# A change to a kernel

A Trainium2 kernel in raw Bass. Each change is traced through the code before it is run; then its result is given, and at the end why.

## The inputs

From the reference program:

~~~python
D_MODEL = 1024
BATCH = 1
SEQ = 1024
DEPTH = 2
GRID_W = 64
CTX_LEN = 256
N_EVEN = (DEPTH + 1) // 2
N_ODD = DEPTH // 2
N_MOD = 6
EPS = 1e-6
POOL_WINDOWS = (2, 4, 8, 16)
N_POOL = 4
POOL_GROUP = 3 * D_MODEL // 16
POOL_WIDTH = N_POOL * POOL_GROUP
FOURIER_WIDTH = D_MODEL // 4
AB_WIDTH = POOL_WIDTH + FOURIER_WIDTH
HEAD_DIM = 64
N_Q_HEADS = D_MODEL // 128
N_KV_HEADS = N_Q_HEADS // 4
GQA_GROUP = N_Q_HEADS // N_KV_HEADS
WINDOW = 128
BLOCK = 128
ROPE_THETA = 10000.0
RWKV_HEADS = D_MODEL // 128
RWKV_WIDTH = RWKV_HEADS * HEAD_DIM
DECAY_LORA = 64
AAA_LORA = 64
GATE_LORA = 128
GN_EPS = 64e-5
ATT_WIDTH = N_Q_HEADS * HEAD_DIM
KV_WIDTH = N_KV_HEADS * HEAD_DIM
CD_SIZES = (ATT_WIDTH, KV_WIDTH, KV_WIDTH, 3 * RWKV_WIDTH, DECAY_LORA, AAA_LORA, GATE_LORA)
CD_WIDTH = 2560
CD_OUT = ATT_WIDTH + RWKV_WIDTH
D_FF = 2816
kernel_name = 'hybrid_pool_fourier_swa_rwkv7_dit'
~~~

The reference program's inputs, by name, type and shape:

~~~text
x: float32 [1, 1024, 1024]
c: float32 [1, 1024]
ctx: float32 [1, 256, 1024]
c_ctx: float32 [1024]
ada_w: float32 [2, 1024, 6144]
ada_b: float32 [2, 6144]
norm1: float32 [2, 1024]
norm2: float32 [2, 1024]
ffn_up: float32 [2, 1024, 5632]
ffn_conv: float32 [2, 3, 5632]
ffn_down: float32 [2, 2816, 1024]
ab_w_in: float32 [1, 1024, 1024]
pool_w: float32 [1, 4, 192, 192]
pool_scale: float32 [1, 768]
fourier_w: float32 [1, 256, 256]
ab_w_out: float32 [1, 1024, 1024]
cd_w_in: float32 [1, 1024, 2560]
q_norm: float32 [1, 64]
k_norm: float32 [1, 64]
attn_sink: float32 [1, 8]
rwkv_conv: float32 [1, 3, 1536]
rwkv_w0: float32 [1, 2, 512]
rwkv_w2: float32 [1, 2, 64, 512]
rwkv_a0: float32 [1, 2, 512]
rwkv_a2: float32 [1, 2, 64, 512]
rwkv_k_k: float32 [1, 512]
rwkv_k_a: float32 [1, 512]
rwkv_r_k: float32 [1, 8, 64]
rwkv_lnx_w: float32 [1, 512]
rwkv_lnx_b: float32 [1, 512]
rwkv_g_up: float32 [1, 128, 512]
cd_w_out: float32 [1, 1024, 1024]
~~~

## The kernel

This version passes the check below. Parts that the changes do not touch are left out, as marked.

~~~python
import numpy as np
import concourse.bass as bass
from concourse import mybir
ALU = mybir.AluOpType
ACT = mybir.ActivationFunctionType
AX = mybir.AxisListType
F32 = mybir.dt.float32
F32R = mybir.dt.float32r
P = 128
D = 1024
KT = D // P
SEQ = 1024
CTX = 256
NT = SEQ + CTX
# ... lines 15 to 27 left out
    def __init__(self, eng, sem, base=0):
        self.eng, self.sem, self.n, self.base = eng, sem, 0, base
# ... lines 30 to 33 left out
class Kernel:
    def __init__(self, nc, a, out):
# ... lines 36 to 42 left out
        self.raw = place("w_raw", [P, 2, KT * P], F32)
# ... lines 44 to 46 left out
        self.uhi = place("u_hi", [P, KT, NT], F32R)
        self.ulo = place("u_lo", [P, KT, NT], F32R)
# ... lines 49 to 65 left out
        self.ps = nc.psum_tensor("ps", [P, 2, 4, 512], F32).__enter__()
    def place(self, name, shape, dt, at=None):
# ... lines 68 to 72 left out
    def sem(self, name):
        sem = self.nc.alloc_semaphore(name)
        self.sems.append(sem)
        return sem
# ... lines 77 to 92 left out
class Weights:
    def __init__(self, K, name, dram, nblk):
        self.K, self.dram, self.nblk = K, dram, nblk
        self.loaded = [K.sem(f"{name}_w_loaded{s}") for s in range(2)]
        self.hi_done = K.sem(f"{name}_w_hi_done")
        self.split = K.sem(f"{name}_w_split")
    def load(self, sp):
        def pair(i, first):
            for s in range(2):
                if not first:
                    sp.wait_ge(self.split, 2 * i + s - 1)
                sp.dma_start(self.K.raw[:, s, :], self.dram[2 * i + s]).then_inc(self.loaded[s], 16)
# ... lines 105 to 107 left out
    def divide_one(self, pool, raw, slot, nth, turn, to=None):
        K = self.K
        hi, lo = to or (K.whi[:, slot, :], K.wlo[:, slot, :])
        pool.wait_ge(self.loaded[raw], 16 * (turn + 1))
        pool.tensor_tensor(hi, K.raw[:, raw, :], K.zero[:, 0:1].to_broadcast([P, KT * P]),
                           ALU.add).then_inc(self.hi_done, 1)
        pool.wait_ge(self.hi_done, nth + 1)
        pool.tensor_tensor(lo, K.raw[:, raw, :], hi, ALU.subtract).then_inc(self.split, 1)
def product(pe, K, slot, s, xhi, xlo, k, sub, cols, start, stop):
    mm = None
    w = slice(sub * P, (sub + 1) * P)
    for n, (wt, x) in enumerate([(K.whi, xhi), (K.whi, xlo), (K.wlo, xhi)]):
        for c, (at, width) in enumerate(cols):
            mm = pe.matmul(K.ps[:, slot, c, 0:width], wt[:, s, w], x[:, k, at:at + width],
                           start=start and n == 0, stop=stop and n == 2)
    return mm
def bank_cols(K, slot, cols=COLS):
# ... lines 125 to 130 stand in the diff
    for i in range(2):
        j = 2 * jj + i
        mm = pe.matmul(bank[32 * j:32 * j + 32, :], K.cond[:, k, :], piece[:, i * 512:(i + 1) * 512],
                       start=k == 0, stop=k == KT - 1)
    return mm
def ada_turn(pe, K, bank, row):
    for b in range(4):
        mm = pe.transpose(bank[:, b * P:(b + 1) * P], row[:, b * P:(b + 1) * P], K.eye[:, :])
    return mm
def ada_mods(dve, K, bank, quad):
    layer, t = quad // 3, 16 * (quad % 3)
    bias = K.S("ada_b")[:, layer * 48 + t:layer * 48 + t + 16]
    return dve.tensor_tensor(
        K.mod[:, layer, t:t + 16, :].rearrange("p (j b) c -> p j b c", j=4),
        bank.rearrange("p (b j x) -> p j b x", b=4, j=4)[:, :, :, 0:2],
        bias.rearrange("p (j b o) -> p j b o", j=4, o=1).to_broadcast([P, 4, 4, 2]), ALU.add)
def gains_of(dve, K, n, conds=(0, 1)):
    part = 1 if n % 2 == 0 else 4
    g = K.S("norm").rearrange("p (n k) -> p n k", n=4)
    for c in conds:
        ins = dve.scalar_tensor_tensor(K.gs[:, n, :, c], K.mod[:, n // 2, part * KT:(part + 1) * KT, c],
                                       1.0, g[:, n, :], ALU.add, ALU.mult)
    return ins
class NormStream:
    CHUNKS = [(0, 512, 0), (512, 512, 0), (1024, 256, 1)]
    POOL_KS = (2, 4, 6)
    RING = 4
    def __init__(self, K, n, at):
        self.K, self.n = K, n
        tag = f"ns{n}"
        self.acc = K.place(f"{tag}_acc", [P, NT], F32, at=at)
        self.sq = K.place(f"{tag}_sq", [P, 2, NT], F32, at=at + 5120)
# ... lines 163 to 165 left out
        (self.squared, self.acc_done, self.summed, self.root, self.inverted, self.spread, self.scaled, self.hi,
         self.u_out, self.lo_dve, self.lo_pool) = [K.sem(f"{tag}_{x}") for x in (
             "squared", "acc", "summed", "root", "inverted", "spread", "scaled", "hi", "u_out", "lo_dve", "lo_pool")]
    def bank(self, c):
        return self.K.ps[:, c % 2, 3, :]
    def gain(self, c, k):
        cond = self.CHUNKS[c][2]
        return self.K.gs[:, self.n, k, cond:cond + 1]
    def shift(self, c, k):
        return self.K.part(self.n // 2, 0 if self.n % 2 == 0 else 3, k, self.CHUNKS[c][2])
    def pooled(self, c, k):
# ... lines 177 to 196 stand in the diff
            mm = pe.matmul(self.bank(c)[:, i:i + 1], self.acc[:, at + i * P:at + (i + 1) * P], self.K.ones[:, 0:1],
                           start=True, stop=True)
        mm.then_inc(self.summed, 1)
    def act_root(self, act, c):
        at, w, _ = self.CHUNKS[c]
        act.wait_ge(self.summed, c + 1)
        act.activation(self.r[:, at // P:(at + w) // P], self.bank(c)[:, 0:w // P], ACT.Sqrt,
                       bias=self.K.epsc[:, 0:1], scale=1.0 / D).then_inc(self.root, 1)
    def dve_invert(self, dve, c):
        at, w, _ = self.CHUNKS[c]
        dve.wait_ge(self.root, c + 1)
        r = self.r[:, at // P:(at + w) // P]
        dve.reciprocal(r, r).then_inc(self.inverted, 1)
    def pe_spread(self, pe, c):
        at, w, _ = self.CHUNKS[c]
        pe.wait_ge(self.inverted, c + 1)
        for i in range(w // P):
            mm = pe.matmul(self.bank(c)[:, i * P:(i + 1) * P],
                           self.r[:, at // P + i:at // P + i + 1].to_broadcast([P, P]), self.K.eye[:, :],
                           start=True, stop=True)
        mm.then_inc(self.spread, 1)
    def dve_scale(self, dve, c, k):
        at, w, _ = self.CHUNKS[c]
        i = 8 * c + k
        dve.wait_ge(self.spread, c + 1)
        if i >= self.RING:
            cj, kj = divmod(i - self.RING, 8)
            if kj in self.POOL_KS:
                dve.wait_ge(self.u_out, self.pooled(cj, kj) + 1)
            else:
                dve.wait_ge(self.lo_dve, self.by_dve(cj, kj) + 1)
        dve.scalar_tensor_tensor(self.t[:, i % self.RING, 0:w], self.K.h[:, k, at:at + w], self.gain(c, k),
                                 self.bank(c)[:, 0:w], ALU.mult, ALU.mult).then_inc(self.scaled, 1)
    def act_hi(self, act, c, k):
        at, w, _ = self.CHUNKS[c]
        i = 8 * c + k
        act.wait_ge(self.scaled, i + 1)
        act.activation(self.K.uhi[:, k, at:at + w], self.t[:, i % self.RING, 0:w], ACT.Identity,
# ... lines 235 to 241 left out
    def dve_lo(self, dve, c, k):
        if k in self.POOL_KS:
            return
        at, w, _ = self.CHUNKS[c]
        i = 8 * c + k
        dve.wait_ge(self.hi, i + 1)
        dve.scalar_tensor_tensor(self.K.ulo[:, k, at:at + w], self.t[:, i % self.RING, 0:w], self.shift(c, k),
                                 self.K.uhi[:, k, at:at + w], ALU.add, ALU.subtract).then_inc(self.lo_dve, 1)
    def pool_lo(self, pool, c, k):
        at, w, _ = self.CHUNKS[c]
        q = self.pooled(c, k)
        pool.wait_ge(self.u_out, q + 1)
        pool.tensor_tensor(self.K.ulo[:, k, at:at + w], self.u[:, q % 2, 0:w], self.K.uhi[:, k, at:at + w],
                           ALU.subtract).then_inc(self.lo_pool, 1)
    def pe_ready(self, pe, c, k):
        if k in self.POOL_KS:
            pe.wait_ge(self.lo_pool, self.pooled(c, k) + 1)
        else:
            pe.wait_ge(self.lo_dve, self.by_dve(c, k) + 1)
def product_at(pe, K, slot, s, xhi, xlo, k, sub, c, at, width, start, stop):
    w = slice(sub * P, (sub + 1) * P)
    for n, (wt, x) in enumerate([(K.whi, xhi), (K.whi, xlo), (K.wlo, xhi)]):
        mm = pe.matmul(K.ps[:, slot, c, 0:width], wt[:, s, w], x[:, k, at:at + width],
                       start=start and n == 0, stop=stop and n == 2)
    return mm
class TokenNorm(NormStream):
    def __init__(self, K, n, n_chunks, added, t_at=None):
        self.K, self.n, self.added = K, n, added
# ... lines 270 to 273 left out
        self.sq = K.place(f"{tag}_sq", [P, 2, 512], F32, at=K.t_at + 2048)
# ... lines 275 to 277 left out
        (self.squared, self.acc_done, self.summed, self.root, self.inverted, self.spread, self.scaled, self.hi,
         self.u_out, self.lo_dve, self.lo_pool) = [K.sem(f"{tag}_{x}") for x in (
             "squared", "acc", "summed", "root", "inverted", "spread", "scaled", "hi", "u_out", "lo_dve", "lo_pool")]
    def act_square(self, act, c, m):
        at, w, _ = self.CHUNKS[c]
        act.wait_ge(self.added, KT * c + m + 1)
        if m == 0 and c >= 2:
            act.wait_ge(self.summed, c - 1)
        if m == 1 and c:
            act.wait_ge(self.acc_done, (KT - 1) * c)
        if m >= 3:
            act.wait_ge(self.acc_done, (KT - 1) * c + m - 2)
        to = self.accs[c % 2][:, 0:w] if m == 0 else self.sq[:, m % 2, 0:w]
        act.activation(to, self.K.h[:, m, at:at + w], ACT.Square).then_inc(self.squared, 1)
    def dve_acc(self, dve, c, m):
        w = self.CHUNKS[c][1]
        dve.wait_ge(self.squared, KT * c + m + 1)
        if m >= 2:
            dve.wait_ge(self.acc_done, (KT - 1) * c + m - 1)
        acc = self.accs[c % 2][:, 0:w]
        dve.tensor_tensor(acc, acc, self.sq[:, m % 2, 0:w], ALU.add).then_inc(self.acc_done, 1)
    def pe_sums(self, pe, c):
        w = self.CHUNKS[c][1]
        pe.wait_ge(self.acc_done, (KT - 1) * (c + 1))
        if c >= 2:
            pe.wait_ge(self.scaled, KT * (c - 1))
        for i in range(w // P):
            mm = pe.matmul(self.bank(c)[:, i:i + 1], self.accs[c % 2][:, i * P:(i + 1) * P], self.K.ones[:, 0:1],
                           start=True, stop=True)
        mm.then_inc(self.summed, 1)
    def steps(self, c, m):
        if c == 0 or m < 2:
            return []
        if self.CHUNKS[c][1] == 512:
# ... lines 312 to 315 left out
    def dve_step(self, dve, c, k):
        for i in ([0, 1] if k == 0 else []) + ([k + 2] if k + 2 < KT else []):
            self.dve_scale(dve, c, i)
        self.dve_lo(dve, c, k)
def start_phase(K):
    nc, a = K.nc, K.a
    K.za = K.place("za", [P, 6, PW], F32, at=K.s_at)
    K.zb = K.place("zb", [P, 2, NT], F32, at=K.s_at + 4 * 6 * PW)
    za = K.za
    norm = NormStream(K, 0, K.s_at)
    row = K.place("ada_row0", [P, 512], F32, at=K.s_at + 28672)
    mats = K.place("dft_mats", [P, 3, 2, 256], F32, at=K.s_at + 24 * PW)
    win = K.place("pool_win", [P, 2, SEQ + 16], F32, at=K.ring_at)
    K.dft_g = K.place("dft_g", [P, 2, 512], F32, at=K.ring_at + 8320)
    first = K.place("ada_first", [P, ADA_PIECES, 1024], F32, at=K.u_at)
    RING = 3
    spare = K.place("ada_ring_s", [P, 2, 1024], F32, at=K.s_at + 41728)
    ring = K.place("ada_ring", [P, 1, 1024], F32, at=K.ring_at + 12416)
    row2 = K.place("ada_row", [P, 512], F32, at=K.s_at + 24 * PW + 4 * NT)
    def piece_of(n):
        return spare[:, n % RING, :] if n % RING < 2 else ring[:, n % RING - 2, :]
    W = Weights(K, "abin", a["ab_in"], KT)
    small_in, x_in, first_in = K.sem("small_in"), [K.sem(f"x_in{k}") for k in range(KT)], [
        K.sem(f"ada_in{k}") for k in range(KT)]
    piece_in, piece_used = [K.sem(f"ada_piece_in{s}") for s in range(RING)], K.sem("ada_piece_used")
    consts, eye0, silu_done, cond0 = K.sem("consts"), K.sem("eye_zero"), K.sem("silu_done"), K.sem("cond_zero")
    rows_done, row_out, turned, mod_done, gains = [K.sem(f"ada_{x}") for x in (
        "rows", "row_out", "turned", "mods", "gains")]
    done, stored, zeroed = K.sem("abin_done"), K.sem("abin_stored"), K.sem("abin_zeroed")
    mats_in, g_done, g_out, win_own = [K.sem(x) for x in ("dft_mats_in", "dft_g_done", "dft_g_out", "pool_win_own")]
    windows = {0: [(0, 128, 2)], 1: [(0, 64, 2), (64, 128, 4)], 2: [(0, 128, 4)],
               3: [(0, 128, 8)], 4: [(0, 64, 8), (64, 128, 16)], 5: [(0, 128, 16)]}
    bursts = {(1, 7): 3}
    for m, ks in ((2, range(1, 8)), (3, (1, 2, 3, 5, 6, 7)), (4, (7,)), (5, range(1, 8)), (6, range(8))):
        for k in ks:
            bursts[m, k] = 1
    with nc.Block() as block:
        @block.sync
# ... lines 354 to 365 stand in the diff
                    sp.wait_ge(piece_used, n - RING + 1)
                sp.dma_start(piece_of(n), a["ada"][1 + n // 16, n % 16]).then_inc(piece_in[n % RING], 16)
            def weights(b):
                sp.wait_ge(W.split, b - 1)
                sp.dma_start(K.raw[:, b % 2, :], a["ab_in"][b]).then_inc(W.loaded[b % 2], 16)
# ... lines 371 to 380 left out
        def _(pool):
# ... lines 382 to 391 left out
            for n in range(2):
                W.divide_one(pool, n % 2, n % 3, n, n // 2)
            for c in range(3):
                for k in norm.POOL_KS:
                    norm.pool_lo(pool, c, k)
                if c == 0:
                    W.divide_one(pool, 0, 2, 2, 1)
            for n in range(3, KT):
                pool.wait_ge(done, n - 2)
                W.divide_one(pool, n % 2, n % 3, n, n // 2)
        @block.scalar
        def _(act):
            act.wait_ge(small_in, 16)
# ... lines 405 to 424 stand in the diff
                if m < 6:
                    act.copy(K.za[:, m, ZA_AT[0]:ZA_AT[0] + SEQ], z[:, 0:SEQ])
                    act.copy(K.za[:, m, ZA_AT[1]:ZA_AT[1] + CTX], z[:, SEQ:NT]).then_inc(stored, 1)
                else:
                    act.copy(K.zb[:, m - 6, :], z).then_inc(stored, 1)
            act.wait_ge(zeroed, 3)
            for m in range(KT):
                if m == 2:
                    for half in range(2):
                        act.wait_ge(g_done, half + 1)
                        act.copy(K.dft_g[:, half, :], K.ps[:, 1, 3, :]).then_inc(g_out, 1)
                evict(m)
                if m == 3:
                    act.wait_ge(piece_used, 16)
                    act.copy(row2[:, :], K.ps[:, 0, 3, :]).then_inc(row_out, 1)
                if m == 6:
                    act.wait_ge(piece_used, 32)
                    act.copy(row2[:, :], K.ps[:, 0, 3, :]).then_inc(row_out, 1)
# ... lines 443 to 452 stand in the diff
                mm = ada_piece(pe, K, K.ps[:, 0, 0, :], first[:, n, :], n)
# ... lines 454 to 459 stand in the diff
                    mm = ada_piece(pe, K, K.ps[:, 0, 3, :], piece_of(i), i % 16)
# ... lines 461 to 478 stand in the diff
                    for k in range(2):
                        mm = pe.matmul(K.ps[:, 1, 3, s * 256:(s + 1) * 256], mats[:, s, k, half * P:(half + 1) * P],
                                       mats[:, 2, k, :], start=k == 0, stop=k == 1)
                mm.then_inc(g_done, 1)
            n = burst(0, bursts[1, 7])
            for m in range(2, KT):
                pe.wait_ge(W.split, m + 1)
                pe.wait_ge(stored, m - 1)
                for k in range(KT):
                    mm = product(pe, K, m % 2, m % 3, K.uhi, K.ulo, k, k, COLS, k == 0, k == KT - 1)
# ... lines 489 to 495 left out
                    if m in (4, 7) and k == 5:
                        pe.wait_ge(row_out, 2 if m == 4 else 3)
# ... lines 498 to 500 left out
                            pe.wait_ge(mod_done, 2)
                        ada_turn(pe, K, K.ps[:, 1, 3, :], row2).then_inc(turned, 1)
                    if (m, k) in bursts:
                        n = burst(n, bursts[m, k])
# ... lines 505 to 529 stand in the diff
            dve.memset(K.za[:, :, 8 + SEQ:24 + SEQ], 0.0).then_inc(zeroed, 1)
            dve.memset(K.za[:, :, 24 + SEQ + CTX:PW], 0.0).then_inc(zeroed, 1)
            dve.tensor_tensor(K.eye2[:, :], K.eye[:, 0:64], K.eye[:, 64:128], ALU.add).then_inc(gains, 1)
            own = Chain(dve, win_own)
            edge = K.S("edge").rearrange("p (w s e) -> p w s e", w=4, s=2)
            dve.wait_ge(zeroed, 3)
            def pool_windows(t, p0, p1, w):
                wi = w.bit_length() - 2
                for at, size in zip(ZA_AT, (SEQ, CTX)):
                    cur, n, s, b = za[p0:p1, t, at - 8:at + size + 8], size + 16, 1, 0
                    while s < w:
                        n -= s
                        nxt = win[p0:p1, b, :]
                        own.link(dve.tensor_tensor(nxt[:, 0:n], cur[:, 0:n], cur[:, s:s + n], ALU.add))
# ... lines 544 to 561 left out
def add_gated(dve, K, layer, part, m, slot, segs):
    for c, (at, n) in enumerate(segs):
        ins = dve.scalar_tensor_tensor(K.h[:, m, at:at + n], bank_cols(K, slot)[:, at:at + n],
                                       K.part(layer, part, m, c), K.h[:, m, at:at + n], ALU.mult, ALU.add)
    return ins
class OutProduct:
    def __init__(self, K, tag, dram, layer, n_chunks, y_dram):
        self.K, self.dram, self.layer, self.y_dram = K, dram, layer, y_dram
        self.loaded = [K.sem(f"{tag}_w_loaded{s}") for s in range(2)]
        self.hi_done, self.split = K.sem(f"{tag}_w_hi_done"), K.sem(f"{tag}_w_split")
        self.done, self.added = K.sem(f"{tag}_tile_done"), K.sem(f"{tag}_added")
        self.norm = TokenNorm(K, 2 * layer + 1, n_chunks, self.added)
        self.chunks = self.norm.CHUNKS[0:n_chunks]
# ... lines 575 to 582 left out
    def weight(self, part, m, k):
        K = self.K
# ... lines 585 to 588 left out
        at = SEQ + (k % 2) * P
        return (K.uhi, K.ulo)[part][:, 4 * (m - 3 - self.n_side) + k // 2, at:at + P]
    def block(self, part, m):
        K = self.K
# ... lines 593 to 597 left out
        return (K.uhi, K.ulo)[part][:, i:i + 4, SEQ:NT]
# ... lines 599 to 601 left out
    def load(self, sp):
        for n, m in enumerate(range(self.ready, KT)):
            if n >= 2:
                sp.wait_ge(self.split, n - 1)
            sp.dma_start(self.K.raw[:, n % 2, :], self.dram[m]).then_inc(self.loaded[n % 2], 16)
        sp.wait_ge(self.split, KT - self.ready)
    def divide(self, pool):
        K = self.K
        for n, m in enumerate(range(self.ready, KT)):
            raw = K.raw[:, n % 2, :].rearrange("p (a b) -> p a b", a=4)
            hi, lo = self.block(0, m), self.block(1, m)
            pool.wait_ge(self.loaded[n % 2], 16 * (n // 2 + 1))
            pool.tensor_tensor(hi, raw, K.zero[:, 0:1].rearrange("p (a b) -> p a b", a=1).to_broadcast([P, 4, 256]),
                               ALU.add).then_inc(self.hi_done, 1)
            pool.wait_ge(self.hi_done, n + 1)
            pool.tensor_tensor(lo, raw, hi, ALU.subtract).then_inc(self.split, 1)
    def round_y(self, act, c, k):
        at, w, _ = self.chunks[c]
# ... lines 620 to 622 left out
        act.copy(self.K.uhi[:, k, x], self.y[k][:, x]).then_inc(self.y_hi, 1)
    def split_y(self, dve, c, k):
        K = self.K
        at, w, _ = self.chunks[c]
        x = slice(at, at + w)
        dve.wait_ge(self.y_hi, KT * c + k + 1)
        dve.tensor_tensor(K.ulo[:, k, x], self.y[k][:, x], K.uhi[:, k, x], ALU.subtract).then_inc(self.y_split, 1)
    def pe_tile(self, pe, c, m):
        K = self.K
        at, w, _ = self.chunks[c]
        if c == 0 and m >= self.ready:
            pe.wait_ge(self.split, m - self.ready + 1)
        if m >= 2:
            pe.wait_ge(self.added, KT * c + m - 1)
        for k in range(KT):
            if self.y_dram is not None and m == 0:
                pe.wait_ge(self.y_split, KT * c + k + 1)
            for n, (part, x) in enumerate([(0, K.uhi), (0, K.ulo), (1, K.uhi)]):
# ... lines 641 to 643 left out
    def pe(self, pe):
        for c in range(len(self.chunks)):
            for m in range(KT):
                self.pe_tile(pe, c, m)
                if c and m == 0:
                    self.norm.pe_sums(pe, c - 1)
                if c and m == 1:
                    self.norm.pe_spread(pe, c - 1)
    def dve(self, dve):
        K, norm = self.K, self.norm
# ... lines 654 to 656 left out
        for c, (at, w, cond) in enumerate(self.chunks):
            for m in range(KT):
                if c and m == 1:
                    norm.dve_invert(dve, c - 1)
                dve.wait_ge(self.done, KT * c + m + 1)
                dve.scalar_tensor_tensor(K.h[:, m, at:at + w], K.ps[:, m % 2, c, 0:w], K.part(self.layer, 2, m, cond),
                                         K.h[:, m, at:at + w], ALU.mult, ALU.add).then_inc(self.added, 1)
# ... lines 664 to 676 left out
        norm = self.norm
# ... lines 678 to 694 left out
    for at, n in segs:
# ... lines 696 to 702 left out
class InProduct:
    STEPS = {(1, 5): [0], (1, 6): [1], (1, 7): [2], (2, 0): [3], (2, 2): [4], (2, 4): [5], (2, 6): [6], (2, 7): [7]}
    def __init__(self, K, end_added):
        self.K = K
        self.st = K.place("cd_stage", [P, 3, NT], F32, at=K.s_at + 20480)
        self.W = Weights(K, "cdin", K.a["cd_in"], ZT)
        self.norm = TokenNorm(K, 2, 3, end_added, K.s_at + 10240)
# ... lines 710 to 718 left out
    def pool(self, pool, down_done, before_last, end_done):
        W, norm = self.W, self.norm
# ... lines 721 to 739 left out
    def pe(self, pe):
        K, W, norm = self.K, self.W, self.norm
        for c, (at, w) in enumerate(COLS[:2]):
            for m in range(2):
                pe.wait_ge(W.split, m + 1)
# ... lines 745 to 756 left out
        for m in range(2, ZT):
            pe.wait_ge(W.split, m + 1)
# ... lines 759 to 764 left out
    def act(self, act):
        K, norm, st, rc = self.K, self.norm, self.st, self.K.S("rconv")
# ... lines 767 to 778 left out
        for m in range(ZT + 1):
# ... lines 780 to 792 left out
            elif m == 18:
                act.activation(st[0:64, m % 3, :], z[0:64, :], ACT.Tanh)
                act.copy(st[64:128, m % 3, :], z[64:128, :]).then_inc(self.ready, 1)
            elif m == 19:
                act.activation(o, z, ACT.Sigmoid).then_inc(self.ready, 1)
            else:
                act.copy(o, z).then_inc(self.ready, 1)
# ... lines 800 to 812 left out
        K, norm, st, rc = self.K, self.norm, self.st, self.K.S("rconv")
# ... lines 814 to 823 left out
class ModRows:
# ... lines 825 to 827 left out
        self.K = K
# ... lines 829 to 841 left out
        at = 96 + (4 * e + r if r < 4 else 32 + 8 * e + 2 * (r - 4))
# ... lines 843 to 851 left out
    def dve_finish(self, dve):
        K = self.K
        bias = K.S("ada_b")[:, 48:96]
        self.over(dve)
        dve.tensor_tensor(K.mod[:, 1, :, 0], K.mod[:, 1, :, 0], bias, ALU.add).then_inc(self.biased, 1)
        dve.tensor_tensor(K.mod[:, 1, 0:16, 1], K.mod[:, 1, 0:16, 1], bias[:, 0:16], ALU.add).then_inc(self.biased, 1)
# ... lines 858 to 861 left out
def ffn_phase(K, tag, dram, layer, cols, segs, y_dram=None, out=None):
    nc = K.nc
    proj = OutProduct(K, tag, dram, layer, len(cols), y_dram)
    norm = proj.norm
    tag = f"ffn{layer}"
    n_tok = cols[-1][0] + cols[-1][1]
    G = GROUPS
    W = Weights(K, tag, K.a["ffn"][layer], 6 * G)
# ... lines 870 to 883 left out
        at = tap0 + t * 44 + (q % 2) * FT + q // 2 + 2 * g
# ... lines 885 to 902 left out
    with nc.Block() as block:
        @block.sync
        def _(sp):
# ... lines 906 to 913 left out
            else:
                sp.wait_ge(W.split, 6 * G)
# ... lines 916 to 955 left out
        def _(pe):
            def first_pair():
                for c, (at, w, _) in enumerate(norm.CHUNKS[0:len(cols)]):
                    for q in range(2):
                        pe.wait_ge(W.split, q + 1)
# ... lines 961 to 970 left out
            def up(g, par):
                if is_early(g) and g == 0:
                    first_pair()
                for q in range(2 if is_early(g) and g == 0 else 0, 4):
# ... lines 975 to 977 left out
                    pe.wait_ge(W.split, before_up(g) + q + 1)
# ... lines 979 to 981 left out
            def down(g, par):
                pe.wait_ge(W.split, before_down(g) + 2)
# ... lines 984 to 1007 left out
            def down_end():
                pe.wait_ge(W.split, 6 * G)
# ... lines 1010 to 1067 left out
        def _(dve):
            per_conv = 2 * len(segs) - 1
            per_group = 2 * (2 * per_conv + 2)
            def activation(own, g, par, f):
                dve.wait_ge(conv_done, 4 * g + 2 * f + 2)
                dve.wait_ge(silu_done, 2 * g + f + 1)
                own.link(dve.tensor_tensor(cv[:, 1, 0:n_tok], cv[:, 1, 0:n_tok], cv[:, 0, 0:n_tok], ALU.mult))
                if not is_early(g) and f == 0:
                    dve.wait_ge(down_done, 8 * (g - 1))
                own.link(dve.tensor_copy(K.act_hi[:, par, f, 0:n_tok], cv[:, 1, 0:n_tok]))
                dve.tensor_tensor(K.act_lo[:, par, f, 0:n_tok], cv[:, 1, 0:n_tok],
                                  K.act_hi[:, par, f, 0:n_tok], ALU.subtract).then_inc(act_ready, 1)
# ... lines 1080 to 1107 left out
            def down_end():
                if mods is not None:
                    mods.dve_finish(dve)
                for c, (at, w, cond) in enumerate(chunks):
                    for m in range(KT):
# ... lines 1113 to 1115 left out
                        dve.scalar_tensor_tensor(K.h[:, m, at:at + w], K.ps[:, m % 2, c, 0:w], K.part(layer, 5, m, cond),
                                                 K.h[:, m, at:at + w], ALU.mult, ALU.add).then_inc(end_added, 1)
# ... lines 1118 to 1124 left out
def pool_fourier_phase(K):
    nc, a = K.nc, K.a
    za, zb = K.za, K.zb
    HALF = SEQ // 2
# ... lines 1129 to 1131 left out
    G = K.dft_g
# ... lines 1133 to 1149 left out
    with nc.Block() as block:
        @block.sync
        def _(sp):
# ... lines 1153 to 1158 left out
            for m in range(ABOUT_FIRST):
                if m >= 2:
                    sp.wait_ge(next_lo, m - 1)
                sp.dma_start(K.raw[:, m % 2, :], a["ab_out"][m]).then_inc(next_in[m % 2], 16)
        @block.gpsimd
        def _(pool):
            for m in range(ABOUT_FIRST):
                pool.wait_ge(next_in[m % 2], 16 * (m // 2 + 1))
                pool.tensor_tensor(K.whi[:, m, :], K.raw[:, m % 2, :], K.zero[:, 0:1].to_broadcast([P, KT * P]),
                                   ALU.add).then_inc(next_hi, 1)
                pool.wait_ge(next_hi, m + 1)
                pool.tensor_tensor(K.wlo[:, m, :], K.raw[:, m % 2, :], K.whi[:, m, :], ALU.subtract).then_inc(next_lo, 1)
# ... lines 1171 to 1228 left out
        def _(act):
            for t in range(NPQ):
                act.wait_ge(pq_done, t + 1)
                n = 256 if t == FT4 else 512
                act.copy(PQ[:, t, 0:n], K.ps[:, 1, t % 3, 0:n]).then_inc(pq_out, 1)
            for n, m in enumerate(order):
# ... lines 1235 to 1240 left out
                if m >= 6:
                    act.copy(even[:, m - 6, :], K.ps[:, 0, 2 * (m - 6), :])
                    act.copy(yt[:, HALF:HALF + 1], K.ps[:, 1, m - 6, CTX:CTX + 1])
                    act.copy(yt[:, SEQ:NT], K.ps[:, 1, m - 6, 0:CTX]).then_inc(y_out, 1)
# ... lines 1245 to 1248 left out
        def _(dve):
# ... lines 1250 to 1254 left out
            for n, m in enumerate(order):
# ... lines 1256 to 1261 left out
                dve.tensor_copy(K.uhi[:, m, :], yt[:, :]).then_inc(y_hi, 1)
                dve.wait_ge(y_hi, n + 1)
                dve.tensor_tensor(K.ulo[:, m, :], yt[:, :], K.uhi[:, m, :], ALU.subtract).then_inc(y_split, 1)
def attention_phase(K):
# ... lines 1266 to 1269 left out
    at = [K.u_at]
# ... lines 1271 to 1304 left out
    sq = K.place("att_sq", [P, NT + 2 * SEQ], F32, at=K.ring_at)
# ... lines 1306 to 1325 left out
    CHUNKS = [(2, 0, 512), (2, SEQ, CTX), (0, 0, 512), (1, 0, 512), (2, 512, 512), (0, 512, 512), (1, 512, 512)]
# ... lines 1327 to 1374 left out
    with nc.Block() as block:
# ... lines 1376 to 1403 left out
        def _(pool):
# ... lines 1405 to 1428 left out
            def sink_offset(b):
                g, s = b // NB, b % 2
                pool.wait_ge(topped, 4 * b + 4)
                pool.tensor_tensor(ds[:, s, :], sink[:, g, :], ntop[:, s, :], ALU.add).then_inc(ds_done, 1)
            def denominators(b):
# ... lines 1434 to 1436 left out
                pool.tensor_tensor(den[:, s, :], tot[:, s, :], es[:, s, :], ALU.add).then_inc(den_done, 1)
# ... lines 1438 to 1459 left out
        def _(pe):
# ... lines 1461 to 1489 left out
            def scores(b, h):
                g, i, n = b // NB, b % NB, 4 * b + h
                ks = keys(b)
                W = P * len(ks)
# ... lines 1494 to 1623 left out
        def _(act):
            def square(g, x):
                if x == 2:
                    act.wait_ge(k_in, 32 * (g + 1))
                else:
                    act.wait_ge(q_in[x], 16 * (g + 1))
                if g == 1:
                    act.wait_ge(sums_done, 1 if x == 2 else 2)
                r = slice(x_at(x, 0), x_at(x, NT if x == 2 else SEQ))
                act.activation(sq[:, r], X[:, r], ACT.Square).then_inc(x_square, 1)
# ... lines 1634 to 1638 left out
            def high(c):
# ... lines 1640 to 1645 left out
                if x == 2:
                    act.copy(khi[:, g, col:col + w], X[:, r]).then_inc(k_hi, 1)
# ... lines 1648 to 1650 left out
                for hh in range(2):
                    q = slice(64 * hh, 64 * hh + 64)
                    act.copy(qs[q, 2 * x + hh, col:col + w], X[q, r]).then_inc(q_hi, 1)
# ... lines 1654 to 1658 left out
            def exponents(b, h):
                g, i, s, n = b // NB, b % NB, b % 2, 4 * b + h
                W = P * len(tiles(b))
# ... lines 1662 to 1670 left out
            def p_copy(b, j):
# ... lines 1672 to 1677 left out
                act.copy(pT[:, t % RING, :, :].rearrange("p h c -> p (h c)"), pt_ps(t)).then_inc(p_act, 1)
            def spread_out(b):
# ... lines 1680 to 1682 left out
                act.copy(rs[:, :], rs_ps).then_inc(rs_done, 1)
# ... lines 1684 to 1727 left out
        def _(dve):
# ... lines 1729 to 1733 left out
            def rope(c):
# ... lines 1735 to 1744 left out
                dve.tensor_tensor(X[:, r], t1[:, n % 2, 0, 0:w], t1[:, n % 2, 1, 0:w], ALU.add).then_inc(roped, 1)
# ... lines 1746 to 1841 left out
CL = 64
# ... lines 1843 to 1856 left out
        self.K = K
        self.at, self.low = K.u_at, K.w_at
# ... lines 1859 to 1894 left out
        self.sq = keep("sq", [P, 256])
# ... lines 1896 to 1918 left out
def rwkv_phase(K):
# ... lines 1920 to 1931 left out
    (const_in, tail_in, eyes, one_set, halves, b1_ready, b1_read, b2_ready, b2_read, s_init, sg_done, kk2_done,
     c_done, cx_done, e_done, pend_done, x_done, km_done, inv_done, akk_done, scaled, sum_done, bp_done,
     be_done, squared, inv_v_done, shifted, moved, move_out, read, read_out, fin, y_early_in) = [K.sem("rw_" + n) for n in (
# ... lines 1935 to 1939 left out
    HALF = [slice(0, 64), slice(64, 128)]
# ... lines 1941 to 2054 left out
    BETA, KAPPA, VALUE, BR, KA, KR = 0, 4, 8, 10, 14, 18
# ... lines 2056 to 2079 left out
    with nc.Block() as engines:
# ... lines 2081 to 2140 left out
        def _(pool):
# ... lines 2142 to 2152 left out
            pool.tensor_scalar(R.der[:, :, 0:4], R.vec[:, :, 0:4], 0.5, 0.0, ALU.mult, ALU.add).then_inc(halves, 1)
            pool.tensor_scalar(R.der[:, :, 4:5], R.vec[:, :, 5:6], 0.5, 0.0, ALU.mult, ALU.add).then_inc(halves, 1)
            pool.tensor_scalar(R.der[:, :, 5:6], R.vec[:, :, 5:6], -0.5, 1.0, ALU.mult, ALU.add).then_inc(halves, 1)
# ... lines 2156 to 2166 left out
        def _(pe):
# ... lines 2168 to 2239 left out
            def rows(k):
                g, r = prep(k)
                if uses_b2(k):
                    pe.wait_ge(b2_read, b2_rows(k))
                    if g is not None and r in LORA:
# ... lines 2245 to 2248 left out
                        for part, side in ((0, 0), (1, 1), (0, 1), (1, 0)):
                            to = (B2[:, 0:256], B1[:, 256:512])[part]
# ... lines 2251 to 2259 left out
                    if t is not None:
                        pe.wait_ge(squared, tails_before(*t) + 1)
# ... lines 2262 to 2269 left out
            def tile_step(k, age):
# ... lines 2271 to 2292 left out
                elif n == 1:
                    pe.wait_ge(tm_out[s], turn + 1)
                    for kind, src in enumerate((R.beta, R.kappa)):
                        for d in range(2):
                            for c, hp in both:
                                to = bank(s, hp)[HALF[c], kind * 256:(kind + 1) * 256].rearrange("p (m d x) -> p d m x", m=2, d=2)
# ... lines 2299 to 2353 left out
                else:
                    pe.wait_ge(w_out[s], turn + 1)
                    for d in range(2):
                        for c, hp in both:
                            gq = bank(s, c)[HALF[hp], d * P:(d + 1) * P]
                            to, x = (gq, BR + 1) if latent(t) else (gq[:, 0:CL], 1)
                            to = to.rearrange("p (k c) -> p k c", c=CL)
# ... lines 2361 to 2392 left out
        def _(act):
            def squares(k):
                g, r = prep(k)
                if g is not None and r == 0:
# ... lines 2397 to 2404 left out
                    act.activation(R.kk2[:, :], R.k_in[:, g % 2, :], ACT.Square, scale=R.vec[:, p, 4:5]).then_inc(kk2_done, 1)
# ... lines 2406 to 2456 left out
            def gates(k):
                g, r = prep(k)
                if g is not None and r == GATE and latent_group(g):
# ... lines 2460 to 2464 left out
                    act.copy(R.gate[:, p % 2, at:at + 256], B2[:, 0:256]).then_inc(b2_read, 1)
            def centred(k):
                t = tail_at(k, 0)
                if t is not None:
                    n = tails_before(*t)
                    act.wait_ge(b1_read, centre_read(n))
                    act.activation(R.sq[:, :], R.yc[:, n % 2, :], ACT.Square).then_inc(squared, 1)
            def tile_step(k, age):
# ... lines 2473 to 2481 left out
                elif 3 <= n < 3 + 2 * LV and n % 2 == 1:
                    act.wait_ge(b2_ready, b2_turn(k) + 1)
                    act.copy(X[:, s].rearrange("p h c -> p (h c)"), B2[:, 256:512]).then_inc(b2_read, 1)
                elif 3 < n < 3 + 2 * LV:
# ... lines 2486 to 2489 left out
                    if n == ZSTEP:
                        act.wait_ge(b2_ready, B2_USED[k] + 1)
                        act.copy(AZ[:, s, :, 64:128], B2[:, 0:256].rearrange("p (u c) -> p u c", c=CL)).then_inc(b2_read, 1)
                elif n == 3 + 2 * LV:
                    act.wait_ge(w_done[s], turn + 1)
                    act.copy(TW[:, s].rearrange("p (b i) c -> p b (i c)", b=2), banks(s)[:, :, 0:256]).then_inc(w_out[s], 1)
# ... lines 2496 to 2527 left out
        def _(dve):
# ... lines 2529 to 2532 left out
            def background(k):
# ... lines 2534 to 2570 left out
                if t is not None:
                    at = tail_cols(*t)
                    n = tails_before(*t)
                    if n:
                        dve.wait_ge(squared, n)
# ... lines 2576 to 2585 left out
            def last_scans(k):
                for which, n in last_steps(k):
# ... lines 2588 to 2590 left out
                    if n < NC - 1:
                        at = LAST_MOVES.index((which, n))
                        dve.wait_ge(moved, at + 1)
                        dve.scalar_tensor_tensor(R.S[:, which, (n + 1) % 2, :], bank(2 - 2 * which, n % 2)[:, 0:64],
                                                 R.pend[:, (PAIRS - 1) % 2, d, c:c + 1], R.HP[:, d, c, :], ALU.mult,
                                                 ALU.add).then_inc(move_out, 1)
# ... lines 2597 to 2599 left out
                    dve.tensor_tensor(y, y, bank(1, n % 2)[:, 0:64] if which else bank(2, 1)[:, 0:64],
                                      ALU.add).then_inc(read_out, 1)
            def finish(k):
# ... lines 2603 to 2609 left out
                dve.scalar_tensor_tensor(z, z, R.vec[:, p, 8:9], R.bonus[:, p % 2, at:at + 256], ALU.add,
                                         ALU.add).then_inc(shifted, 1)
# ... lines 2612 to 2614 left out
            def prepare(k):
# ... lines 2616 to 2619 left out
                if r in (2, 3):
# ... lines 2621 to 2626 left out
                    dve.tensor_tensor_scan(R.c[:, d, way], R.one[:, d, way], R.sg[:, d, way], 0.0, ALU.mult,
                                           ALU.add).then_inc(c_done, 1)
# ... lines 2629 to 2650 left out
                if r == 6:
# ... lines 2652 to 2654 left out
                    if latent_group(g):
                        n = latents_upto(g)
                        dve.tensor_tensor(R.bp[:, :], R.km[:, 0, :], R.km[:, 1, :], ALU.add).then_inc(sum_done, 1)
# ... lines 2658 to 2733 left out
    K = Kernel(nc, a, out)
    K.z = nc.dram_tensor("z_scratch", (ZT, P, NT), F32, kind="Internal").ap()
    K.y = nc.dram_tensor("y_scratch", (KT, P, SEQ), F32, kind="Internal").ap()
# ... lines 2737 to 2764 left out
    norm = np.concatenate([_tiles(f[n][l]) for l in range(2) for n in ("norm1", "norm2")], axis=1)
# ... lines 2766 to 2841 left out
        before = src < dst if way == 0 else src > dst
# ... lines 2843 to 2873 left out
~~~

## The check

Each version is built for the chip and then run in the instruction-level simulator with its race detector on. The run must end, and the outputs must be finite and agree with the reference within bounds. A version can fail by a data race, a semaphore race, a deadlock, NaN or inf, wrong values, a read of memory that it has not written, or a refusal by the build. The simulator fills memory that was never written with NaN and refuses most reads of bytes that still belong to an earlier tile.

## Change 1, to the kernel above

~~~diff
--- before.py
+++ after.py
@@ -125,6 +125,8 @@
     n = cols[-1][0] + cols[-1][1]
     return K.ps[:, slot, :, :].rearrange("p b c -> p (b c)")[:, 0:n]
 ADA_PIECES = 16
+PAIR_STEPS = [(0, k) for k in range(4)] + [(m, k - 4 * m) for k in range(4, KT) for m in range(2)] + [
+    (1, k) for k in range(4, KT)]
 ABOUT_FIRST = 3
 def ada_piece(pe, K, bank, piece, n):
     k, jj = n // 2, n % 2
@@ -177,20 +179,24 @@
         return sum(1 for i in range(8 * c + k) if i % 8 in self.POOL_KS)
     def by_dve(self, c, k):
         return 8 * c + k - self.pooled(c, k)
-    def act_square(self, act, m):
-        K = self.K
-        if m >= 3:
-            act.wait_ge(self.acc_done, m - 2)
-        to = self.acc[:, :] if m == 0 else self.sq[:, m % 2, :]
-        act.activation(to, K.h[:, m, :], ACT.Square).then_inc(self.squared, 1)
-    def dve_acc(self, dve, m):
-        dve.wait_ge(self.squared, m + 1)
+    def act_square(self, act, c, m):
+        at, w, _ = self.CHUNKS[c]
+        j = 7 * c + m - 1
+        if m >= 1 and j >= 2:
+            act.wait_ge(self.acc_done, j - 1)
+        to = self.acc[:, at:at + w] if m == 0 else self.sq[:, j % 2, 0:w]
+        act.activation(to, self.K.h[:, m, at:at + w], ACT.Square).then_inc(self.squared, 1)
+    def dve_acc(self, dve, c, m):
+        at, w, _ = self.CHUNKS[c]
+        j = 7 * c + m - 1
+        dve.wait_ge(self.squared, 8 * c + m + 1)
         if m >= 2:
-            dve.wait_ge(self.acc_done, m - 1)
-        dve.tensor_tensor(self.acc[:, :], self.acc[:, :], self.sq[:, m % 2, :], ALU.add).then_inc(self.acc_done, 1)
+            dve.wait_ge(self.acc_done, j)
+        acc = self.acc[:, at:at + w]
+        dve.tensor_tensor(acc, acc, self.sq[:, j % 2, 0:w], ALU.add).then_inc(self.acc_done, 1)
     def pe_sums(self, pe, c):
         at, w, _ = self.CHUNKS[c]
-        pe.wait_ge(self.acc_done, KT - 1)
+        pe.wait_ge(self.acc_done, 7 * (c + 1))
         if c >= 2:
             pe.wait_ge(self.scaled, 8 * (c - 1))
         for i in range(w // P):
@@ -354,12 +360,14 @@
         def _(sp):
             sp.dma_start(K.small[:, :], a["small"]).then_inc(small_in, 16)
             for k in range(KT):
-                sp.dma_start(K.h[:, k, :], a["x"][k]).then_inc(x_in[k], 16)
-            for k in range(KT):
                 for jj in range(2):
                     sp.dma_start(first[:, 2 * k + jj, :], a["ada"][0, 2 * k + jj]).then_inc(first_in[k], 16)
-                if k < 2:
-                    sp.dma_start(K.raw[:, k, :], a["ab_in"][k]).then_inc(W.loaded[k], 16)
+            for c, (at, w, _) in enumerate(norm.CHUNKS):
+                for k in range(KT):
+                    sp.dma_start(K.h[:, k, at:at + w], a["x"][k][:, at:at + w]).then_inc(x_in[k], 16)
+                if c == 0:
+                    for b in range(2):
+                        sp.dma_start(K.raw[:, b, :], a["ab_in"][b]).then_inc(W.loaded[b], 16)
             sp.dma_start(mats[:, :, :, :], a["dft_ch"]).then_inc(mats_in, 16)
             def piece(n):
                 if n >= RING:
@@ -405,20 +413,23 @@
             act.wait_ge(cond0, 1)
             act.activation(K.cond[:, :, 0:2], K.S("cond").rearrange("p (k c) -> p k c", c=2),
                            ACT.Silu).then_inc(silu_done, 1)
+            act.wait_ge(rows_done, 1)
+            act.copy(row[:, :], K.ps[:, 0, 0, :]).then_inc(row_out, 1)
+            def square(c, m):
+                act.wait_ge(x_in[m], 16 * (c + 1))
+                norm.act_square(act, c, m)
             for m in range(KT):
-                act.wait_ge(x_in[m], 16)
-                norm.act_square(act, m)
+                square(0, m)
             act.wait_ge(consts, 5)
             norm.act_root(act, 0)
-            norm.act_root(act, 1)
-            act.wait_ge(rows_done, 1)
-            act.copy(row[:, :], K.ps[:, 0, 0, :]).then_inc(row_out, 1)
             act.wait_ge(mod_done, 1)
             for c in range(3):
                 for k in range(KT):
-                    if (c, k) == (1, 4):
-                        norm.act_root(act, 2)
                     norm.act_hi(act, c, k)
+                    if c < 2:
+                        square(c + 1, k)
+                if c < 2:
+                    norm.act_root(act, c + 1)
             def evict(m):
                 act.wait_ge(done, m + 1)
                 z = bank_cols(K, m % 2)
@@ -443,10 +454,6 @@
         @block.tensor
         def _(pe):
             pe.wait_ge(consts, 5)
-            norm.pe_sums(pe, 0)
-            norm.pe_sums(pe, 1)
-            norm.pe_spread(pe, 0)
-            norm.pe_spread(pe, 1)
             pe.wait_ge(silu_done, 1)
             for n in range(ADA_PIECES):
                 pe.wait_ge(first_in[n // 2], 32)
@@ -454,6 +461,8 @@
             mm.then_inc(rows_done, 1)
             pe.wait_ge(row_out, 1)
             ada_turn(pe, K, K.ps[:, 0, 1, :], row).then_inc(turned, 1)
+            norm.pe_sums(pe, 0)
+            norm.pe_spread(pe, 0)
             def burst(n, size):
                 for i in range(n, n + size):
                     pe.wait_ge(piece_in[i % RING], 16 * (i // RING + 1))
@@ -461,18 +470,18 @@
                     mm.then_inc(piece_used, 1)
                 return n + size
             for c, (at, w, _) in enumerate(norm.CHUNKS):
-                for m in range(2):
-                    pe.wait_ge(W.split, m + 1)
-                    for k in range(KT):
-                        if m == 0:
-                            norm.pe_ready(pe, c, k)
-                        mm = product_at(pe, K, m, m, K.uhi, K.ulo, k, k, c, at, w, k == 0, k == KT - 1)
-                        if (c, m, k) == (1, 0, 5):
-                            norm.pe_spread(pe, 2)
-                    if c == 2:
+                for m, k in PAIR_STEPS:
+                    if (m, k) == (1, 4) and c < 2:
+                        norm.pe_sums(pe, c + 1)
+                    if m == 0:
+                        norm.pe_ready(pe, c, k)
+                    if k == 0:
+                        pe.wait_ge(W.split, m + 1)
+                    mm = product_at(pe, K, m, m, K.uhi, K.ulo, k, k, c, at, w, k == 0, k == KT - 1)
+                    if c == 2 and k == KT - 1:
                         mm.then_inc(done, 1)
-                    if (c, m) == (0, 0):
-                        norm.pe_sums(pe, 2)
+                if c < 2:
+                    norm.pe_spread(pe, c + 1)
             def channels(half):
                 pe.wait_ge(mats_in, 16)
                 for s in range(2):
@@ -505,25 +514,24 @@
             assert n == 32
         @block.vector
         def _(dve):
-            for m in range(1, KT):
-                norm.dve_acc(dve, m)
-            norm.dve_invert(dve, 0)
-            norm.dve_invert(dve, 1)
             dve.wait_ge(turned, 1)
             dve.wait_ge(small_in, 16)
             ada_mods(dve, K, K.ps[:, 0, 1, :], 0).then_inc(mod_done, 1)
             dve.wait_ge(mod_done, 1)
             gains_of(dve, K, 0).then_inc(gains, 1)
             dve.wait_ge(gains, 1)
-            todo = [(c, k) for c in range(3) for k in range(KT)]
-            norm.dve_scale(dve, *todo[0])
-            norm.dve_scale(dve, *todo[1])
-            for i, (c, k) in enumerate(todo):
-                if (c, k) == (1, 5):
-                    norm.dve_invert(dve, 2)
-                if i + 2 < len(todo):
-                    norm.dve_scale(dve, *todo[i + 2])
-                norm.dve_lo(dve, c, k)
+            for m in range(1, KT):
+                norm.dve_acc(dve, 0, m)
+            for c in range(3):
+                norm.dve_invert(dve, c)
+                norm.dve_scale(dve, c, 0)
+                norm.dve_scale(dve, c, 1)
+                for k in range(KT):
+                    if k + 2 < KT:
+                        norm.dve_scale(dve, c, k + 2)
+                    norm.dve_lo(dve, c, k)
+                    if c < 2 and k >= 1:
+                        norm.dve_acc(dve, c + 1, k)
             dve.wait_ge(norm.lo_pool, norm.pooled(3, 0))
             dve.wait_ge(norm.lo_dve, norm.by_dve(3, 0))
             dve.memset(K.za[:, :, 0:8], 0.0).then_inc(zeroed, 1)
~~~

### Trace

1. The diff, in order.
   - `PAIR_STEPS`: new step list for weight tiles 0 and 1.
   - `act_square`, `dve_acc`, `pe_sums`: work per chunk; `acc` columns, `sq[:, j % 2]`, `squared`, `acc_done`.
   - Sync queue: `first` loads move ahead; x is loaded in three column chunks per k, all incrementing `x_in[k]`; raw weights follow chunk 0.
   - Act: row copy moves ahead of the squares; squares of chunk c+1 alternate with `act_hi` of chunk c; `act_root(c + 1)` follows.
   - PE: norm sums and spread move after `ada_turn`; the product loop runs `PAIR_STEPS`; sums and spread of chunk c+1 go inside it.
   - DVE: mods and gains first, then acc of chunk 0, then per chunk invert, scale, lo, and acc of the next chunk.

2. `PAIR_STEPS` by hand: (0,0) to (0,3), then (0,4),(1,0),(0,5),(1,1),(0,6),(1,2),(0,7),(1,3), then (1,4) to (1,7). That is 16 steps, each (m,k) once and k rising per m. Two groups are open together. Does one `start` clear the other's bits? Tile 0 uses `ps[:, 0, c]` and tile 1 uses `ps[:, 1, c]`, different banks. The Trainium skill's PSUM page confines a clear to the bank the output starts in, so neither group loses its sum.

3. Square and acc counts. For c=0, m=1: j=0, no acc wait, `sq` slot 0; m=3: j=2, waits `acc_done >= 1`, and the first acc (j=0) has then read slot 0. For c=1, m=0 writes `acc[:, 512:1024]`, a fresh range; m=1: j=7, slot 1, waits 6, so j=5 is finished. For c=2, m=7: j=20, slot 0, waits 19, and j=18 is accumulated at count 19. On DVE, c=1, m=1 waits `squared >= 10`, which covers squares (1,0) and (1,1); m=2 waits `acc_done >= 8`, the preceding acc. The last count is 21, matching `7 * (c + 1)` for c=2. These rings are closed.

4. Banks of the norm. `bank(0)` and `bank(2)` are `ps[:, 0, 3]`, `bank(1)` is `ps[:, 1, 3]`. Can `pe_sums(2)` overwrite chunk 0's spread values while DVE reads them? It carries `pe.wait_ge(self.scaled, 8 * (c - 1))`, i.e. 8, all of chunk 0's scales. `pe_spread` waits `inverted`, which follows `root`, so Act has read the sums. The ada banks ahead of the product loop are `ps[:, 0, 0]` and `ps[:, 0, 1]`: the first product into bank 0 follows `row_out`, and the chunk 1 product into bank 1 follows `pe_ready`, whose chain starts after `mod_done`. No bank is met by two engines at once.

5. Could the reordering deadlock? Act waits `silu_done`'s producers, then `rows_done`; PE reaches that after `first_in >= 32`, with no norm wait ahead. Act increments `row_out`, PE turns, DVE makes mods and gains, then serves acc. Act's m=3 square needs acc 1, which DVE reaches without any later Act work. `act_root(0)` needs `summed >= 1`; PE is at `pe_sums(0)` after the turn. The chain opens.

6. Steady state, c=0, k=4. Act does hi(0,4), then square (1,4), which waits j-1 = 9, acc (1,2). DVE issued acc (1,2) after scale (0,4) and before scale (0,5). Scale (0,6) waits for item 2 of the ring: k=2 is in `POOL_KS`, so it waits `u_out`, an Act product of hi(0,2). All of these point backward in time. At the end of chunk 0, DVE finishes acc (1,7), PE's `pe_sums(1)` before (1,4) needs 14 and gets it, Act roots, DVE inverts, PE spreads after its loop. Chunk 2 behaves the same with 21. No cycle is visible; the pool's remaining lines are unchanged in order.

7. `done`: at c=2 only, steps (0,7) and (1,7) each add 1, in that order. `evict(0)` reads slot 0 while PE writes slot 1. The counts stay at 2 for tiles 0 and 1.

8. Aliases. `first` lies at `K.u_at`, under the u tiles. Hi writes follow `mod_done`, which follows the turn, the row copy and all PE reads of `first`. `row` at `s_at + 28672` is now written before the squares; `acc` ends at 5120 and `sq` at 15360, so those are clear. The exact places of r, t and u are left out; their relation to `row` was not altered.

9. Loads of x. The producer is:
   `sp.dma_start(K.h[:, k, at:at + w], a["x"][k][:, at:at + w]).then_inc(x_in[k], 16)`
   run for c=0, 1, 2. Between the three passes stand only the two raw weight loads, without waits. The consumer is:
   `act.wait_ge(x_in[m], 16 * (c + 1))`.
   For m=0: three DMAs each add 16 to `x_in[0]`; Act waits 16 before reading columns 0:512, 32 before 512:1024, 48 before 1024:1280. Is chunk 1's load ordered after the wait for 16? The sync queue waits on nothing from Act or from `x_in`, so all three may be in flight while Act sits at 16.

10. Does same-queue issue order save it? The Trainium skill's DMA page says completion is not FIFO per issuing engine, and that two DMAs in flight on one semaphore let an early threshold be met by a mix of both loads' engine completions. With 128 partitions, 16 engines each post +1: for example 15 from chunk 0 and 1 from chunk 1 make 16 while part of columns 0:512 is missing. The same holds for 32 with chunks 1 and 2; only 48, the full total, is sound.

11. Comparison with neighbours. `first_in[k]` also takes two loads, but its single threshold is 32, the total. `W.loaded` takes reloads only behind `W.split`, and `piece_in` only behind `piece_used`. Before the change `x_in[k]` had one load and one threshold. The new waits at 16 and 32 have neither protection. The first two raw loads use `W.loaded[0]` and `W.loaded[1]`, one each, and are sound.

12. Weighing. Compute rings, banks and progress close. The one fault is the partial thresholds on `x_in[m]` with three unordered increments outstanding, present on every schedule because no edge exists. The unordered read of `K.h` is its consequence, but the defect itself is a wait that different increments can meet. The forecast is a semaphore race, first at `x_in` with threshold 16.

Verdict before the run: it fails with a semaphore race (chance of passing: 8 in 100).

### Result

The version failed with a semaphore race.

~~~text
SemaphoreRace: Activation (I-278) waits for semaphore $116 x_in0 >= 16, which can be met by SP (I-102) (incremented it to 16) and also by SP (I-120) (incremented it to 48): on hardware the wait may pass after either.
~~~

## Trying a fix

Steps 9 and 10 already found this: `x_in0` at threshold 16 is the wait of `square(0, 0)`, and I-102 and I-120 are two of its three unordered SP loads. A repair must order each later increment after the counted ones; a wait on the sync queue suffices.

~~~diff
--- before.py
+++ after.py
@@ -365,4 +365,6 @@
             for c, (at, w, _) in enumerate(norm.CHUNKS):
                 for k in range(KT):
+                    if c:
+                        sp.wait_ge(x_in[k], 16 * c)
                     sp.dma_start(K.h[:, k, at:at + w], a["x"][k][:, at:at + w]).then_inc(x_in[k], 16)
                 if c == 0:
~~~

Each `x_in[k]` now has one load in flight, so 16, 32 and 48 each have one meaning for Act and for the sync queue. The new waits need only loads already issued, so they close no cycle and need no new semaphore. The raw weights follow chunk 0 unchanged. The remaining risk is a second fault hidden by the first, in the reordered norm or in left-out lines; the printed counts and banks appear to close. Chance of passing: 85 in 100.

The patched version passed the check.

The run confirms that the two new lines remove the race and that no second fault showed; the patched version was not run on a chip. The patch cures the fault: each later load of a tile is issued only once the earlier ones have landed. It gives up having several chunks of one tile in flight, and each wait holds back every load behind it on the sync queue. The try's "must" was too strict: a later increment ordered after Act's own wait is safe as well, and so is a load with a semaphore of its own.

## Why change 1 failed

The message reports that an increment which the wait for 16 does not count can also meet it. Such an increment is safe when it is ordered after the wait or after the increments that the wait counted; here it was ordered after neither. The Trainium skill's DMA page gives the chip's reason, a semaphore that counts engine completions. By that page a chip could square columns of `K.h` that have not landed, so the result could be wrong there too. Before the change, one load of `K.h[:, k, :]` per semaphore protected these lines.

The trace in hindsight. The forecast was right. Steps 9 and 10 decided it, and step 11 rightly separated the fault from `first_in`, with one threshold of 32, and from the reloads held by `W.split` and `piece_used`.

Step 6's "an Act product of hi(0,2)" and step 8's view of r, t and u rested on left-out lines. Step 8's "was not altered" holds for the places alone: the diff moves the copy into `row` from behind the first two `act_root` calls to ahead of all three, so the order of the writes to `r` and `row` did change. The patched version keeps the reordered rings, pair loop and ada order, so the simulator raised nothing against them; for the chip that settles nothing.

To carry over. When one DMA is split into several that keep its semaphore, check for each consumer's wait that every increment it does not count is ordered after that wait or after the increments it counts, or let the consumer wait for the full total; issue order on one queue does not make partial thresholds safe.
